# A change to a kernel

A Trainium2 kernel in raw Bass. Each change is traced through the code before it is run; then its result is given, and at the end why.

## The inputs

From the reference program:

~~~python
D_MODEL = 1024
BATCH = 1
SEQ = 512
DEPTH = 2
GRID_W = 64
CTX_LEN = 256
N_MIXERS = 2
N_FNET_LAYERS = (DEPTH + 1) // 2
N_RWKV_LAYERS = DEPTH // 2
N_VRES_LAYERS = N_RWKV_LAYERS - 1
FNET_GROUPS = 4
FNET_GROUP_DIM = D_MODEL // FNET_GROUPS
HEAD_SIZE = 64
N_HEADS = D_MODEL // HEAD_SIZE
D_DECAY_LORA = 64
D_AAA_LORA = 64
D_MV_LORA = 32
D_GATE_LORA = 128
N_DIRS = 2
N_EXPERTS = 16
D_EXPERT = 1024
CAPACITY_FACTOR = 2
NORM_EPS = 1e-6
LNX_EPS = 64e-5
CHUNK = 128
D_MIX = D_MODEL
GMLP_HEADS = 4
GMLP_HEAD_DIM = 64
GMLP_W = GMLP_HEADS * GMLP_HEAD_DIM
SSD_HEADS = 6
SSD_HEAD_DIM = 64
SSD_W = SSD_HEADS * SSD_HEAD_DIM
SSD_GROUPS = 2
SSD_STATE = 64
SSD_CONV = 4
SSD_XBC = SSD_W + 2 * SSD_GROUPS * SSD_STATE
MLA_HEADS = 6
MLA_NOPE = 64
MLA_ROPE = 32
MLA_V = 64
MLA_W = MLA_HEADS * MLA_V
MLA_Q_RANK = 384
MLA_KV_RANK = 256
ROPE_BASE = 10000.0
D_FF = 4 * D_MODEL
EPS = 1e-6
IN_WIDTHS = (2 * GMLP_W, SSD_W, SSD_XBC, SSD_HEADS, MLA_Q_RANK, MLA_KV_RANK, MLA_ROPE)
def setup_inputs(seed=0):
    out = dict(first_inputs(seed))
    for name, value in second_inputs(seed + 1).items():
        if name != "x":
            out[name + "_2"] = value
    return out
def setup_inputs(seed=0):
    import zlib
    import numpy as np
    out = dict(_drawn_inputs(seed))
    spreads = {}
    factors = {'ada_b': 3.055,
     'fnet_bo': 8.0,
     'rw_w1': 3.51,
     'rw_w2': 3.481,
     'rw_lnx_b': 8.0,
     'gmlp_v_norm_g_2': 8.0,
     'gmlp_b_s_2': 8.0,
     'ssd_conv_b_2': 2.832,
     'ssd_norm_g_2': 4.084,
     'mla_q_norm_g_2': 8.0,
     'mla_kv_norm_g_2': 8.0,
     'final_norm_g_2': 2.816}
    for name, (base, spread) in spreads.items():
        noise = np.random.default_rng([zlib.crc32(name.encode()), seed]).standard_normal(out[name].shape)
        drawn = base * np.exp(spread * noise) if base else spread * noise
        out[name] = __import__('jax').numpy.asarray(drawn.astype(out[name].dtype))
    for name, factor in factors.items():
        out[name] = (out[name] * factor).astype(out[name].dtype)
    return out
~~~

## The kernel

This version passes the check below. Parts that the changes do not touch are left out, as marked.

~~~python
import math
from contextlib import ExitStack
import numpy as np
import concourse.bass as bass
from concourse import mybir
F32 = mybir.dt.float32
F32R = mybir.dt.float32r
ALU = mybir.AluOpType
ACT = mybir.ActivationFunctionType
AX = mybir.AxisListType.X
P = 128
D = 1024
KT = D // P
TX, TC = 512, 256
TA = TX + TC
# ... lines 16 to 21 left out
CH = 64
# ... lines 23 to 25 left out
STREAMS = ("kk", "kka0", "kka1", "kd0", "kd1", "lw0", "lw1", "r", "g")
# ... lines 27 to 32 left out
    off, at = 0, {}
# ... lines 34 to 38 left out
        at[name] = off
# ... lines 40 to 127 left out
def build(nc, a, out, table):
    marks = {}
    ctx = ExitStack()
    with ctx:
        def sb(name, shape):
            return ctx.enter_context(nc.sbuf_tensor(name, shape, F32))
        def semaphore(name):
# ... lines 135 to 156 left out
        scr, scr_r = both("scr", [P, SCRW])
        ps = ctx.enter_context(nc.psum_tensor("ps", [P, 8, 512], F32))
        dram = {s: nc.dram_tensor(f"st_{s}", (P, KT, TA), F32).ap() for s in STREAMS}
# ... lines 160 to 172 left out
        sems = {
            "T": semaphore("tensor_done"), "V": semaphore("vector_done"),
            "A": semaphore("scalar_done"), "G": semaphore("pool_done"),
            "const": semaphore("constants_loaded"), "out": semaphore("output_stored"),
        }
        for i in range(NSLOT):
            sems[f"slot{i}"] = semaphore(f"weight_slot_{i}_loaded")
        for i in range(5):
            sems[f"st{i}"] = semaphore(f"stage_tile_{i}_stored_by_pool")
            sems[f"sa{i}"] = semaphore(f"stage_tile_{i}_stored_by_scalar")
        for i in range(8):
            sems[f"dk{i}"] = semaphore(f"decay_tile_{i}_stored")
        for i in range(4):
            sems[f"sg{i}"] = semaphore(f"gate_tile_{i}_stored")
        sems["wkvc"] = semaphore("scan_constants_loaded")
        for i in range(2, 7):
            sems[f"x{i}"] = semaphore(f"early_expert_weight_{i}_loaded")
        for i in range(2):
            sems[f"ld{i}"] = semaphore(f"chunk_buffer_{i}_loaded")
            for n in range(2):
                sems[f"lv{i}{n}"] = semaphore(f"values_{i}_{n}_loaded")
                sems[f"lf{i + 2 * n}"] = semaphore(f"first_values_{i + 2 * n}_loaded")
        for m in range(KT):
            sems[f"pk{m}"] = semaphore(f"bonus_operands_{m}_loaded")
            sems[f"pv{m}"] = semaphore(f"value_and_gate_{m}_loaded")
        sems["hs"] = semaphore("tokens_stored")
        for i in range(1, 4):
            sems[f"gr{i}"] = semaphore(f"token_rows_{i}_gathered")
        sems["aux"] = semaphore("stage_constants_loaded")
        sems["dft"] = semaphore("dft_tables_loaded")
        tensor_done, vector_done, scalar_done, pool_done = (sems[e] for e in "TVAG")
        inputs_in, constants_in, output_out = sems["const"], sems["aux"], sems["out"]
        count = dict.fromkeys(sems, 0)
        waited = {}
        def did(e, ins, name=None, by=1):
            count[e] += by
            if name is not None:
                assert name not in marks, name
                marks[name] = (e, count[e])
        def at(step):
            e, v = table.get(step, ("T", 1)) if not table else table[step]
            return sems[e], v
        def later(eng, step):
            e, v = table.get(step, ("T", 1)) if not table else table[step]
            fresh = waited.get((eng.engine, e), 0) < v
            if fresh:
                waited[eng.engine, e] = v
            return fresh
# ... lines 221 to 246 left out
            return ps[:, b, :]
        def tile(eng, key):
            if later(eng, key):
                eng.wait_ge(*at(key))
            return ps[:, table["bank." + key][1] if table else 0, :]
        plan = weight_plan(a)
        apart = {name: off for name, off in zip(
            [f"wg1.1.{r}.{n}" for r in range(2) for n in range(2)] + ["wd1.0.0.0"],
            (8192, 10240, 12288, 4096, 6144))}
        when = {name: i for i, (name, _) in enumerate(plan)}
        place, before, taken = {}, {}, [(-1, None)] * NSLOT
        for name, src in plan:
            if name in apart:
                place[name] = (None, tile_shape(name, src))
                continue
            s = min(range(NSLOT), key=lambda n: taken[n][0])
            assert taken[s][0] < when[name], name
            place[name], before[name] = (s, tile_shape(name, src)), taken[s][1]
            taken[s] = (when[LASTS.get(name, name)], name)
        def release(name):
            return "wf." + (name[:-3] if name[-3:] == ".hi" else name)
        def slot_free(eng, name):
            if before[name] is not None:
                if later(eng, release(before[name])):
                    eng.wait_ge(*at(release(before[name])))
        def split_high(act, name):
            s, (rows, cols) = place[name]
            n = rows // P * cols
            if later(act, "w." + name):
                act.wait_ge(*at("w." + name))
            slot_free(act, name + ".hi")
            did("A", act.activation(ring_r[:, place[name + ".hi"][0], 0:n], ring[:, s, 0:n], ACT.Copy).then_inc(scalar_done, 1), "wh." + name)
        def split_low(eng, name, e="V", done=vector_done):
            s, (rows, cols) = place[name]
            n = rows // P * cols
            if later(eng, "wh." + name):
                eng.wait_ge(*at("wh." + name))
            did(e, eng.tensor_tensor(ring_r[:, s, 0:n], ring[:, s, 0:n], ring_r[:, place[name + ".hi"][0], 0:n].bitcast(F32),
                                     ALU.subtract).then_inc(done, 1), "ws." + name)
        def split_weight(pe, name):
            if later(pe, "ws." + name):
                pe.wait_ge(*at("ws." + name))
            rows, cols = place[name][1]
            return [ring_r[:, place[w][0], 0:rows // P * cols].rearrange("p (k c) -> p k c", c=cols) for w in (name + ".hi", name)]
        def weight(pe, name, of=ring):
            if later(pe, "w." + name):
                pe.wait_ge(*at("w." + name))
            s, (rows, cols) = place[name]
            n = max(1, rows // P)
            if name in apart:
                return S(apart[name], n, cols)
            return of[0:min(P, rows), s, 0:n * cols].rearrange("p (k c) -> p k c", c=cols)
        DFT_C = S(12288, 2, 256)
        DFT_TC = S(13312, 2, 512)
        DFT_T = S(14336, 4, 2 * TX)
        block = ctx.enter_context(nc.Block())
        def wkv_first_loads(sp):
            if later(sp, f"s.kd1.{KT - 1}"):
                sp.wait_ge(*at(f"s.kd1.{KT - 1}"))
            if later(sp, "xj5.0"):
                sp.wait_ge(*at("xj5.0"))
            did("wkvc", sp.dma_start(RST, a["rst"]).then_inc(sems["wkvc"], 16), by=16)
            did("wkvc", sp.dma_start(MD[:, :, :], a["md"].rearrange("p (d c) -> p d c", d=2)).then_inc(sems["wkvc"], 16), by=16)
            did("wkvc", sp.dma_start(LM[:, :, :], a["lm"].rearrange("p (d c) -> p d c", d=2)).then_inc(sems["wkvc"], 16), "wkvc", by=16)
            for step in [f"s.{x}.{KT - 1}" for x in ("kk", "kka0", "kka1", "kd0", "kd1")] + [f"s.lw{d}.{m}" for d in range(2) for m in range(4, KT)]:
                if later(sp, step):
                    sp.wait_ge(*at(step))
            if later(sp, f"xj5.{KT - 1}"):
                sp.wait_ge(*at(f"xj5.{KT - 1}"))
            steps = list(units())
            for u, d, c, img, first in steps[0]:
                for n, s, h in chunk_streams(d, False):
                    did(f"ld{d}", sp.dma_start(LD[h, d, n, :].rearrange("p (k t) -> p k t", t=CH),
                                               dram[s][h, :, c * CH:c * CH + CH]).then_inc(sems[f"ld{d}"], 16), by=16)
                marks[f"ld{u}"] = (f"ld{d}", count[f"ld{d}"])
            if later(sp, "lg.0"):
                sp.wait_ge(*at("lg.0"))
            for m in range(4, KT):
                if later(sp, f"s.v.{m}"):
# ... lines 326 to 337 stand in the diff
                    sp.wait_ge(*at(step))
            for m in range(4, KT):
                for step in (f"s.lw1.{m}", f"s.v.{m}", f"s.r.{m}", f"s.g.{m}"):
                    if later(sp, step):
# ... lines 342 to 354 stand in the diff
                    value_loads(sp, u, d, c)
        def value_loads(eng, u, d, c):
            sem = f"lv{d}{u // 2 % 2}" if u >= 4 else f"lf{u}"
            for q in range(2):
                did(sem, eng.dma_start(SV[u // 2 % 2][d][q][rows(q), :, :],
                                       values_dram[c * CH:c * CH + CH, :].rearrange("t (j q f) -> t q j f", q=2, f=CH)[:, q]).then_inc(sems[sem], 16), by=16)
            marks[f"lv{u}"] = (sem, count[sem])
        V, A_, T_, G_ = "V", "A", "T", "G"
        def col(name, i):
            return vec[:, VEC[name] + i:VEC[name] + i + 1]
        NEXT = {"moe0": "n1", "post": "m1", "moe1": "n20", "wout0": "n30", "mlp0": "n21", "wout1": "n31", "mlp1": "end"}
        EARLY = ["m0"] + list(NEXT.values()) if STOP is None else list(NEXT.values())[:-1]
        def residual_scalar(act, tag, segs, norm, tiles=range(KT)):
            w = sum(s[1] for s in segs)
            if norm in SQUARES:
                for m in tiles:
                    if later(act, f"{tag}.x{m}"):
                        act.wait_ge(*at(f"{tag}.x{m}"))
                    for n, sq in enumerate(SQUARES[norm]):
                        scale = col("final_g", m) if n else 1.0
                        did(A_, act.activation(sq[:, m, :], X[:, m, 0:w], ACT.Square, scale=scale).then_inc(scalar_done, 1))
                    marks[f"{norm}.sq{m}"] = (A_, count[A_])
                    if norm in HIGH:
                        if later(act, f"{norm}.u{m}"):
                            act.wait_ge(*at(f"{norm}.u{m}"))
                        if norm[1] == "2":
                            slot_free(act, f"i{norm[2]}.hh.{m // 4}")
                        did(A_, act.activation(high_tile(norm, m), H[:, m, 0:TX], ACT.Copy).then_inc(scalar_done, 1), f"{HIGH[norm]}hh{m}")
                        if m in (4, 5):
                            if norm[1] == "2":
                                split_high(act, f"i{norm[2]}.cq.{m - 4}")
                            else:
                                high_weights(act, int(norm[2]), m - 4)
                return
            for m in tiles if norm in EARLY else ():
                if later(act, f"{tag}.x{m}"):
                    act.wait_ge(*at(f"{tag}.x{m}"))
                did(A_, act.activation(H[:, m, 0:w], X[:, m, 0:w], ACT.Square).then_inc(scalar_done, 1), f"{norm}.sq{m}")
        def norm_sum(dve, norm, k, w):
            if later(dve, f"{norm}.sq{k}"):
                dve.wait_ge(*at(f"{norm}.sq{k}"))
            if later(dve, f"{norm}.sq0"):
                dve.wait_ge(*at(f"{norm}.sq0"))
            if norm in SQUARES:
                for sq in SQUARES[norm]:
                    did(V, dve.tensor_tensor(sq[:, 0, :], sq[:, 0, :], sq[:, k, :], ALU.add).then_inc(vector_done, 1))
                dve.wait_ge(*own(dve, V))
                if k == KT - 1:
                    marks[f"{norm}.sum"] = (V, count[V])
                return
            did(V, dve.tensor_tensor(H[:, 0, 0:w], H[:, 0, 0:w], H[:, k, 0:w], ALU.add).then_inc(vector_done, 1))
            dve.wait_ge(*own(dve, V))
            if k == KT - 1:
                marks[f"{norm}.sum"] = (V, count[V])
        def squares_scalar(act, tag, segs):
            w = sum(s[1] for s in segs)
            for k in range(KT) if tag not in EARLY else ():
                did(A_, act.activation(H[:, k, 0:w], X[:, k, 0:w], ACT.Square).then_inc(scalar_done, 1), f"{tag}.sq{k}")
        def root_scalar(act, tag, segs):
            rs = small_rs
            for s0, sn in segs if tag in ADA_OF else ():
                if later(act, f"free.{tag}.ss{s0}"):
                    act.wait_ge(*at(f"free.{tag}.ss{s0}"))
                did(A_, act.activation(rs[:, s0:s0 + sn], NEWTON[:, 0, s0:s0 + sn], ACT.Abs_reciprocal_sqrt).then_inc(scalar_done, 1), f"root.{tag}.{s0}")
            for s0, sn in segs if tag not in ADA_OF else ():
                t = tile(act, f"{tag}.ss{s0}")
                did(A_, act.activation(rs[:, s0:s0 + sn], t[:, 0:sn], ACT.Abs_reciprocal_sqrt, bias=eps[:, 0:1], scale=1.0 / D).then_inc(scalar_done, 1), f"free.{tag}.ss{s0}")
        def shift_scalar(act, tag, segs, behind=None):
            layer, n = ADA_OF[tag]
            if later(act, f"adb.{ADA_BLOCKS * layer + 12 * n + 3}"):
                act.wait_ge(*at(f"adb.{ADA_BLOCKS * layer + 12 * n + 3}"))
            for k in range(KT):
                if later(act, f"{tag}.g{k}"):
                    act.wait_ge(*at(f"{tag}.g{k}"))
                for i, (s0, sn) in enumerate(segs):
                    did(A_, act.activation(H[:, k, s0:s0 + sn], H[:, k, s0:s0 + sn], ACT.Identity,
                                           bias=ada[:, layer, 24 * n + k, i:i + 1]).then_inc(scalar_done, 1))
                marks[f"{tag}.h{k}"] = (A_, count[A_])
                if behind:
# ... lines 434 to 469 left out
        def mean_vector(dve, norm, to, tmp=None):
# ... lines 471 to 812 left out
        def gated_high(act, j):
            steps = [f"free.pb1.{j}"]
            if j == 3:
                steps.append("ux1.11")
            if j in (4, 5):
                steps.append(release(before["yh"]))
            if j == 6:
                steps.append("free.pb1.7")
            if j == 7:
                steps.append("ux1.15")
            for step in steps:
# ... lines 824 to 1211 left out
        def moe_scalar(act, i):
# ... lines 1213 to 1227 left out
            def rounded(tt):
                did(A_, act.activation(HTH[i][tt], HT[:, tt, :], ACT.Copy).then_inc(scalar_done, 1), f"hth{i}.{tt}")
                if i == 0:
                    did("hs", act.dma_start(tokens_dram[tt * P:tt * P + P, :], HT[:, tt, :]).then_inc(sems["hs"], 16), "hs" if tt == 5 else None, by=16)
# ... lines 1232 to 1369 left out
        def moe_pool(pool, i):
# ... lines 1371 to 1377 left out
            for q in range(1, 4) if i == 0 else ():
# ... lines 1379 to 1381 left out
                for j in range(3):
                    did(f"gr{q}", pool.indirect_dma_start(
                        TOKEN_ROWS[(q - 1) % 2][j], None, tokens_dram, bass.IndirectOffsetOnAxis(ap=INDEX[:, q - 1, j:j + 1], axis=0),
                    ).then_inc(sems[f"gr{q}"], 16), f"gr{q}" if j == 2 else None, by=16)
# ... lines 1386 to 1388 left out
            for r in (0, 32, 64, 96):
                did("aux", pool.dma_start(sel[r:r + NE, :, :], a["sel"].rearrange("e (j p) -> e j p", p=P)).then_inc(constants_in, 16), f"sel{i}" if r == 96 else None, by=16)
# ... lines 1391 to 1520 left out
        def rw_vector(dve):
# ... lines 1522 to 1590 left out
            for un in first_step:
                chunk_scan(dve, *un)
# ... lines 1593 to 1597 left out
        def stored(stream, m, s, w):
            return dram[stream][:, m, 0:w], ST[s][:, 0:w]
        def rw_scalar(act):
            def store_keys(m):
                if later(act, f"kout.{m}"):
                    act.wait_ge(*at(f"kout.{m}"))
                for s, stream in enumerate(("kk", "kka0", "kka1", "kd0", "kd1")):
                    did(f"sa{s}", act.dma_start(*stored(stream, m, s, TA)).then_inc(sems[f"sa{s}"], 16), f"s.{stream}.{m}", by=16)
# ... lines 1606 to 1683 left out
        def rw_pool(pool):
            for k in XX_POOL:
                shifted(pool, G_, pool_done, k)
            def store(stream, m, s, w, after):
                if later(pool, after):
                    pool.wait_ge(*at(after))
                did(f"st{s}", pool.dma_start(*stored(stream, m, s, w)).then_inc(sems[f"st{s}"], 16), f"s.{stream}.{m}", by=16)
            for n in range(2 * KT):
# ... lines 1692 to 1694 left out
                did(f"dk{n % 8}", pool.dma_start(dram[f"lw{d}"][:, m, :], LW[n % 8]).then_inc(sems[f"dk{n % 8}"], 16), f"s.lw{d}.{m}", by=16)
            def store_values(m):
# ... lines 1697 to 1699 left out
                did(f"st{m % 4}", pool.dma_start(values_dram.rearrange("(t p) f -> p t f", p=P)[:, 3 * h:3 * h + 3, 256 * n:256 * n + 256],
                                                 ST[m % 4][:, 0:TA].rearrange("p (t f) -> p t f", f=256)).then_inc(sems[f"st{m % 4}"], 16), f"s.v.{m}", by=16)
# ... lines 1702 to 1725 left out
        LD = H[:, :, :].rearrange("p k t -> p (k t)").rearrange("p (b s n) -> p b s n", b=2, s=6)
# ... lines 1727 to 1735 left out
        EM = [EPX[0][:, :, 0:CH], EPX[1][:, :, 1:CH + 1]]
        BK = [take_scr(KT, 2, CH) for _ in range(2)]
        MD = take_scr(2, 128)
        PT = take_scr(4, 8)
        assert off <= 12288 + 10 * TA
        off = 12288 + 10 * TA
        ZS = [take_scr(8, CH) for _ in range(2)]
        CS1 = take_scr(512)
        def csum(u):
            return CS1 if u >= 2 and u % 2 else CS0
        assert off <= 12288 + 12 * TA
        off = 12288 + 12 * TA
        LM = take_scr(2, LEVELS * CH)
        RST = take_scr(512)
        off = 0
        YA = take_scr(KT, TX)
        SV_ = [take_scr(8, CH) for _ in range(6)]
        AR = [[X[:, :, TX + 128 * d:TX + 128 * d + 128].rearrange("p k (s t) -> p k s t", s=2) for d in range(2)],
              [take_scr(KT, 2, CH) for _ in range(2)]]
        def held(n, off, *dims):
            t = ring[:, place[f"hold.{n}"][0], off:off + int(np.prod(dims))]
            return t.rearrange("p (a b) -> p a b", b=dims[1])
        NM = [[held(2 + 2 * d + l // 4, (l % 4) * 512, 8, CH) for l in range(LEVELS)] for d in range(2)]
        BKT = [held(3 + 2 * d, 1024, NE, CH) for d in range(2)]
        XI, XT, GT, QB = ([take_scr(8, CH), held(6, 512 * n, 8, CH)] for n in range(4))
        assert off == 11264
        SC = [[held(d, 0, NE, 128) for d in range(2)], [take_scr(NE, 128) for _ in range(2)]]
        assert off == 12288 + 4 * TA
        def chunk_place(b):
            return LD[:, b, 1, :].rearrange("p (j f) -> p j f", f=CH)
        SV = [[[chunk_place(q) for q in range(2)], SV_[0:2]], [SV_[2:4], SV_[4:6]]]
        def units():
            for step in range(NCH):
                pair = []
                for d in range(2):
                    s = step - NCHC
                    if s < 0:
                        c = NCHX + (step if d == 0 else NCHC - 1 - step)
                    else:
                        c = s if d == 0 else NCHX - 1 - s
                    pair.append((2 * step + d, d, c, s >= 0, s < NCHX // 2))
                yield pair
        def rows(q):
            return slice(64 * q, 64 * q + 64)
        def odd(t, q):
            return t.rearrange("p (j q) c -> p j q c", q=2)[:, :, q, :]
        def pairs(t):
            return t[:, 0:256].rearrange("p (j c) -> p j c", c=CH)
        def chunk_streams(d, img):
            lo, hi, every = slice(0, 64), slice(64, 128), slice(0, 128)
            return [(4, f"lw{d}", every), (0, f"kd{d}", lo), (3, f"kd{d}", hi), (3, f"kka{d}", lo), (0, f"kka{d}", hi),
                    (2, "kk", every)] + ([(5, "r", every)] if img else [])
        def chunk_mask(pool, un, l):
            u, d, c, img, first = un
            sc = SC[u // 2 % 2][d]
            if later(pool, f"nb{u}.3"):
                pool.wait_ge(*at(f"nb{u}.3"))
            if u >= 2:
                last = f"G{u - 2}.{l}.1" if l else f"xi{u - 2}.1.1"
                if later(pool, last):
                    pool.wait_ge(*at(last))
            did(G_, pool.tensor_tensor(
                NM[d][l], odd(sc, 1)[:, :, 0:CH],
                LM[:, d, l * CH:l * CH + CH].unsqueeze(1).to_broadcast([P, 8, CH]), ALU.mult).then_inc(pool_done, 1), f"nm{u}.{l}")
        def chunk_strict(pool, u, d, c, img, first):
            ka = odd(SC[u // 2 % 2][d], 0)[:, :, 0:CH]
            did(G_, pool.tensor_tensor(ka, ka, MD[:, d, 0:CH].unsqueeze(1).to_broadcast([P, 8, CH]), ALU.mult).then_inc(pool_done, 1), f"ka{u}")
        def chunk_rise(act, u, d, c, img, first):
            if u >= 2 and later(act, f"til{u - 2}"):
                act.wait_ge(*at(f"til{u - 2}"))
            if later(act, f"cs{u}"):
                act.wait_ge(*at(f"cs{u}"))
            did(A_, act.activation(EP[d], csum(u).rearrange("p (j t) -> p j t", t=CH), ACT.Exp).then_inc(scalar_done, 1), f"rise{u}")
        def chunk_fall(act, u, d, c, img, first):
            if u and later(act, f"til{u - 1}"):
                act.wait_ge(*at(f"til{u - 1}"))
            did(A_, act.activation(EN, csum(u), ACT.Exp, scale=-1.0).then_inc(scalar_done, 1), f"exps{u}")
        def chunk_exps(act, *un):
            chunk_rise(act, *un)
            chunk_fall(act, *un)
        def chunk_evict(act, u, d, c, img, first, groups=(0, 1)):
            sc = SC[u // 2 % 2][d]
            for g in groups:
                for q in range(2):
                    b4 = 2 * g + q
                    t = tile(act, f"A{u}.{b4}").rearrange("p (h c) -> p h c", c=128)
                    if u >= 4:
                        if later(act, f"nm{u - 4}.{LEVELS - 1}"):
                            act.wait_ge(*at(f"nm{u - 4}.{LEVELS - 1}"))
                        if later(act, f"Q{u - 4}.1"):
                            act.wait_ge(*at(f"Q{u - 4}.1"))
                    did(A_, act.activation(odd(sc[rows(1 - q), 8 * g:8 * g + 8, :], 1)[:, :, 0:CH],
                                           t[rows(1 - q), :, 0:CH], ACT.Copy).then_inc(scalar_done, 1))
                    did(A_, act.activation(odd(sc[rows(q), 8 * g:8 * g + 8, :], 0)[:, :, 0:CH],
                                           t[rows(q), :, 0:CH], ACT.Copy).then_inc(scalar_done, 1), f"nb{u}.{b4}")
                    if not img:
                        marks[f"free.A{u}.{b4}"] = (A_, count[A_])
        def v3(t):
            return t.rearrange("p (j t) -> p j t", t=CH)
        def flat(t):
            return t.rearrange("p j t -> p (j t)")
        def chunk_scan(dve, u, d, c, img, first):
            if later(dve, f"ld{u}"):
                dve.wait_ge(*at(f"ld{u}"))
            ld = LD[:, d]
            cs, lw = (csum(u), ld[:, 4, :]) if d == 0 else (csum(u)[:, ::-1], ld[:, 4, ::-1])
            read = u - 1 if u < 3 else u - 2
            if u and later(dve, f"exps{read}"):
                dve.wait_ge(*at(f"exps{read}"))
            did(V, dve.tensor_tensor_scan(cs, RST, lw, 0.0, ALU.mult, ALU.add).then_inc(vector_done, 1), f"cs{u}")
        def chunk_readers(dve, u, d, c, img, first):
            ld = LD[:, d]
            if later(dve, f"rise{u}"):
                dve.wait_ge(*at(f"rise{u}"))
            if u >= 4:
                last = f"Y{u - 4}.1" if u - 4 >= 2 * NCHC else f"Q{u - 4}.1"
                if later(dve, last):
                    dve.wait_ge(*at(last))
            r = AR[(u // 2) % 2][d]
            did(V, dve.scalar_tensor_tensor(r[:, :, 0, :], v3(ld[:, 2, :]), -1.0, EM[d], ALU.mult, ALU.mult).then_inc(vector_done, 1))
            if img:
                did(V, dve.tensor_tensor(r[:, :, 1, :], v3(ld[:, 5, :]), EP[d], ALU.mult).then_inc(vector_done, 1))
            e = CH - 1 if d == 0 else 0
            did(V, dve.tensor_copy(PT[:, u % 4, :], EP[d][:, :, e]).then_inc(vector_done, 1))
        def chunk_writers(dve, u, d, c, img, first):
            ld = LD[:, d]
            if later(dve, f"exps{u}"):
                dve.wait_ge(*at(f"exps{u}"))
            if u >= 2:
                if later(dve, f"T{u - 2}.1"):
                    dve.wait_ge(*at(f"T{u - 2}.1"))
            b = BK[d]
            for n, o in ((0, 0), (1, 3)):
                did(V, dve.tensor_tensor(b[:, :, n, :], v3(ld[:, o, :]), v3(EN), ALU.mult).then_inc(vector_done, 1), f"til{u}" if n else None)
        def chunk_tildes(dve, *un):
            chunk_readers(dve, *un)
            chunk_writers(dve, *un)
        idb = id64[:, :].unsqueeze(1).to_broadcast([P, 8, CH])
        def chunk_begin(dve, u, d, c, img, first):
            if later(dve, f"nm{u}.0"):
                dve.wait_ge(*at(f"nm{u}.0"))
            did(V, dve.tensor_tensor(NM[d][0], NM[d][0], idb, ALU.add).then_inc(vector_done, 1), f"xi{u}.0.0")
            marks[f"xi{u}.0.1"] = marks[f"xi{u}.0.0"]
            if u >= 2 and later(dve, f"G{u - 2}.{LEVELS - 1}.1"):
                dve.wait_ge(*at(f"G{u - 2}.{LEVELS - 1}.1"))
            dve.wait_ge(*own(dve, V))
            did(V, dve.transpose(flat(XT[d][:, :, :]), flat(NM[d][0])).then_inc(vector_done, 1), f"xt{u}.0.0")
            marks[f"xt{u}.0.1"] = marks[f"xt{u}.0.0"]
        def chunk_products(pe, u, d, c, img, first, groups=(0, 1)):
            bk, ar = BK[d], AR[(u // 2) % 2][d]
            if later(pe, f"til{u}"):
                pe.wait_ge(*at(f"til{u}"))
            w = 128 if img else CH
            for g in groups:
                for q in range(2):
                    b = bank(pe, f"A{u}.{2 * g + q}")
                    for n, j in enumerate(range(4 * g, 4 * g + 4)):
                        ins = pe.matmul(b[:, n * 128:n * 128 + w], bk[rows(q), j, :, :],
                                        ar[rows(q), j, :, :] if img else ar[rows(q), j, 0, :], start=True, stop=True)
                    did(T_, ins.then_inc(tensor_done, 1), f"A{u}.{2 * g + q}")
        def wkv_pool(pool):
            for pair in list(units())[1:]:
                for un in pair:
                    chunk_mask(pool, un, 0)
# ... lines 1900 to 1905 left out
        def wkv_scalar(act):
# ... lines 1907 to 1935 left out
            steps = list(units())
            for n in range(NCH + 1):
                now = steps[n] if n < NCH else []
                before = steps[n - 1] if n else []
                after = steps[n + 1] if n + 1 < NCH else []
# ... lines 1941 to 1946 left out
                factor(now, 1, 1)
                first_outputs(before, 1)
                if after:
                    chunk_rise(act, *after[0])
                    chunk_fall(act, *after[0])
                factor(now, 2, 0)
                if after:
                    chunk_rise(act, *after[1])
                factor(now, 2, 1)
                factor(now, 3, 0)
                if now:
                    keys(*now[0])
                factor(now, 3, 1)
                if now:
                    keys(*now[1])
                if after:
                    chunk_fall(act, *after[1])
                factor(now, 4, 0)
                if after:
                    chunk_evict(act, *after[0], (0,))
                factor(now, 4, 1)
                if after:
                    chunk_evict(act, *after[0], (1,))
                factor(now, 5, 0)
                if after:
                    chunk_evict(act, *after[1])
                factor(now, 5, 1)
        def wkv_vector(dve):
            did(V, dve.memset(ZS[0][:, :, :], 0.0).then_inc(vector_done, 1))
            did(V, dve.memset(ZS[1][:, :, :], 0.0).then_inc(vector_done, 1), "z0")
            def lower(u, d, c, img, first, groups=(0, 1)):
                sc = SC[u // 2 % 2][d]
                for b4 in [2 * g + q for g in groups for q in range(2)] if img else ():
                    t = tile(dve, f"A{u}.{b4}").rearrange("p (h c) -> p h c", c=128)
                    g, q = divmod(b4, 2)
                    if later(dve, f"nb{u}.{b4}"):
                        dve.wait_ge(*at(f"nb{u}.{b4}"))
                    if u >= 4 and later(dve, f"Z{u - 4}.1"):
                        dve.wait_ge(*at(f"Z{u - 4}.1"))
                    did(V, dve.tensor_tensor(odd(sc[:, 8 * g:8 * g + 8, :], q)[:, :, CH:2 * CH], t[:, :, CH:2 * CH],
                                             MD[:, d, CH:2 * CH].unsqueeze(1).to_broadcast([P, 4, CH]), ALU.mult).then_inc(vector_done, 1), f"free.A{u}.{b4}")
            def update(pair, l, g):
                for u, d, c, img, first in pair:
                    t = pairs(tile(dve, f"P{u}.{l}.{g}"))
                    x = XI[d][:, 4 * g:4 * g + 4, :]
                    x0 = NM[d][0][:, 4 * g:4 * g + 4, :] if l == 1 else x
                    did(V, dve.tensor_tensor(x, t, x0, ALU.add).then_inc(vector_done, 1), f"xi{u}.{l}.{g}")
                    marks[f"free.P{u}.{l}.{g}"] = (V, count[V])
                if pair and l < LEVELS - 1:
                    dve.wait_ge(*own(dve, V))
                    for u, d, c, img, first in pair:
                        did(V, dve.transpose(flat(XT[d][:, 4 * g:4 * g + 4, :]),
                                             flat(XI[d][:, 4 * g:4 * g + 4, :])).then_inc(vector_done, 1), f"xt{u}.{l}.{g}")
            begun = {c: u for pair in units() for u, d, c, img, first in pair if img and first}
            def outputs(pair, g):
                for u, d, c, img, first in pair:
                    if img and not first:
                        t = pairs(tile(dve, f"Y{u}.{g}"))
                        if later(dve, f"free.Y{begun[c]}.{g}"):
                            dve.wait_ge(*at(f"free.Y{begun[c]}.{g}"))
                        y = YA[:, 4 * g:4 * g + 4, c * CH:c * CH + CH]
                        did(V, dve.tensor_tensor(y, t, y, ALU.add).then_inc(vector_done, 1), f"free.Y{u}.{g}")
            def states(pair, g):
                for u, d, c, img, first in pair:
                    t = pairs(tile(dve, f"Z{u}.{g}"))
                    z = ZS[d][:, 4 * g:4 * g + 4, :]
                    did(V, dve.tensor_tensor(z, t, z, ALU.add).then_inc(vector_done, 1), f"free.Z{u}.{g}")
            def decay(pair):
                dve.wait_ge(*own(dve, V))
                for u, d, c, img, first in pair:
                    z = ZS[d][:, :, :]
                    did(V, dve.tensor_tensor(z, z, PT[:, u % 4, :].unsqueeze(2).to_broadcast([P, 8, CH]), ALU.mult).then_inc(vector_done, 1), f"zn{u}")
            steps = list(units())
            for n in range(NCH + 1):
                now = steps[n] if n < NCH else []
                before = steps[n - 1] if n else []
                after = steps[n + 1] if n + 1 < NCH else []
                if n and now:
                    chunk_begin(dve, *now[1])
# ... lines 2026 to 2037 stand in the diff
                if before and now:
                    decay(before)
                update(now, 2, 1)
                if after:
                    chunk_readers(dve, *after[0])
                update(now, 3, 0)
                if after:
                    chunk_writers(dve, *after[0])
                update(now, 3, 1)
                if after:
                    chunk_readers(dve, *after[1])
                update(now, 4, 0)
                if after:
                    chunk_writers(dve, *after[1])
                    lower(*after[0], (0,))
                update(now, 4, 1)
                if after:
                    lower(*after[0], (1,))
                if after:
                    lower(*after[1], (0,))
                update(now, 5, 0)
                if after:
                    lower(*after[1], (1,))
                    chunk_begin(dve, *after[0])
        def wkv_tensor(pe):
            def each(g):
                return [(j, q, slice((j % 4) * CH, (j % 4) * CH + CH)) for j in range(4 * g, 4 * g + 4) for q in range(2)]
            def factor(pair, l, g):
                both = []
                for u, d, c, img, first in pair:
                    if later(pe, f"nm{u}.{l}"):
                        pe.wait_ge(*at(f"nm{u}.{l}"))
                    b = bank(pe, f"G{u}.{l}.{g}")
                    if later(pe, f"xt{u}.{l - 1}.{g}"):
                        pe.wait_ge(*at(f"xt{u}.{l - 1}.{g}"))
                    both.append((u, d, b))
                for j in range(4 * g, 4 * g + 4):
                    o = slice((j % 4) * CH, (j % 4) * CH + CH)
                    for u, d, b in both:
                        for q in range(2):
                            ins = pe.matmul(b[rows(q ^ d), o], NM[d][l][rows(q), j, :], XT[d][rows(q), j, :],
                                            start=True, stop=True)
                        if j == 4 * g + 3:
                            did(T_, ins.then_inc(tensor_done, 1), f"G{u}.{l}.{g}")
            def update(pair, l, g):
                for u, d, c, img, first in pair:
                    x = NM[d][0] if l == 1 else XI[d]
                    b = bank(pe, f"P{u}.{l}.{g}")
                    if later(pe, f"free.G{u}.{l}.{g}"):
                        pe.wait_ge(*at(f"free.G{u}.{l}.{g}"))
                    if later(pe, f"xi{u}.{l - 1}.{g}"):
                        pe.wait_ge(*at(f"xi{u}.{l - 1}.{g}"))
                    for j, q, o in each(g):
                        ins = pe.matmul(b[rows(q), o], GT[d][rows(q), j, :], x[rows(q), j, :],
                                        start=True, stop=True)
                    did(T_, ins.then_inc(tensor_done, 1), f"P{u}.{l}.{g}")
            def keys(u, d, c, img, first):
                for q in range(2):
                    b = bank(pe, f"T{u}.{q}")
                    for j in range(8):
                        ins = pe.transpose(b[:, j * CH:j * CH + CH], BK[d][rows(q), j, :, :], ident[rows(q), rows(q)])
                    did(T_, ins.then_inc(tensor_done, 1), f"T{u}.{q}")
            def right_ready(u):
                if later(pe, f"lv{u}"):
                    pe.wait_ge(*at(f"lv{u}"))
                for step in [f"ka{u}", f"zn{u - 2}" if u >= 2 else "z0"]:
                    if later(pe, step):
                        pe.wait_ge(*at(step))
            ybank = {}
            def right_side_and_reads(pair):
                for u, d, c, img, first in pair:
                    ar, sc, sv = AR[(u // 2) % 2][d], SC[u // 2 % 2][d], SV[u // 2 % 2][d]
                    right_ready(u)
                    b = bank(pe, f"Q{u}.0")
                    if img:
                        ybank[u, 0] = y = bank(pe, f"Y{u}.0")
                        pinned.add((nbank[0] - 1) % 8)
                    for j in range(4):
                        o = slice(j * CH, j * CH + CH)
# ... lines 2117 to 2186 left out
            steps = list(units())
            for n in range(NCH + 1):
                now = steps[n] if n < NCH else []
                before = steps[n - 1] if n else []
                after = steps[n + 1] if n + 1 < NCH else []
# ... lines 2192 to 2244 left out
        def post_key(sp, m):
            for n, stream in enumerate(("r", "kd0", "kd1")):
                did(f"pk{m}", sp.dma_start(POK[m][n], dram[stream][:, m, 0:TX]).then_inc(sems[f"pk{m}"], 16), by=16)
            marks[f"pk.{m}"] = (f"pk{m}", count[f"pk{m}"])
        def post_keys(sp):
            for u in (2 * NCH - 2, 2 * NCH - 1):
                if later(sp, f"til{u}"):
                    sp.wait_ge(*at(f"til{u}"))
# ... lines 2253 to 2256 left out
        def post_loads(sp):
            def values(m):
                did(f"pv{m}", sp.dma_start(POV[m][0].rearrange("p (t f) -> p t f", f=P),
                                           values_dram[0:TX, m * P:m * P + P].rearrange("(t p) f -> p t f", p=P)).then_inc(sems[f"pv{m}"], 16), by=16)
                did(f"pv{m}", sp.dma_start(POV[m][1], dram["g"][:, m, 0:TX]).then_inc(sems[f"pv{m}"], 16), by=16)
# ... lines 2262 to 2413 left out
        def mla_pool(pool, l):
            did("aux", pool.dma_start(TR[HR, 0, :], a["rope"][:, 0:TX]).then_inc(constants_in, 16), by=16)
            did("aux", pool.dma_start(TR[HS_, 0, :], a["rope"][:, TX:2 * TX]).then_inc(constants_in, 16), by=16)
            did("aux", pool.dma_start(NEG, a["neg"]).then_inc(constants_in, 16), by=16)
            did("aux", pool.dma_start(SM6, a["sm6"]).then_inc(constants_in, 16), by=16)
            did("aux", pool.dma_start(small[0:6, 72:74], a["sm6"][:, 0:2]).then_inc(constants_in, 16), by=16)
            did("aux", pool.dma_start(CAU2, a["caus"]).then_inc(constants_in, 16), by=16)
            did("aux", pool.dma_start(GBC, a["vng"][l]).then_inc(constants_in, 16), by=16)
            did("aux", pool.dma_start(GB, a["gbs"][l].rearrange("p (m t) -> p m t", t=P)).then_inc(constants_in, 16), by=16)
            for n in range(2):
                did("aux", pool.dma_start(WST[n], a["wsT"][l][2 * n:2 * n + 2].rearrange("h s t -> s h t")).then_inc(constants_in, 16), by=16)
# ... lines 2425 to 2714 left out
        def mix_pool(pool, l):
            did("aux", pool.dma_start(scr[0:6, 8192:8960], a["sel6"]).then_inc(constants_in, 16), by=16)
            did("aux", pool.dma_start(RS6, a["rst128"]).then_inc(constants_in, 16), f"ssd2{l}", by=16)
# ... lines 2718 to 3218 left out
        def _(sp):
            def load(dst, src, name):
                did("const", sp.dma_start(dst, src).then_inc(inputs_in, 16), by=16)
# ... lines 3222 to 3230 left out
            for name, src in plan:
# ... lines 3232 to 3244 left out
                if name in apart:
# ... lines 3246 to 3248 left out
                    did(f"x{apart[name] // 2048}", sp.dma_start(S(apart[name], SLOT), tiled).then_inc(sems[f"x{apart[name] // 2048}"], 16), "w." + name, by=16)
# ... lines 3250 to 3258 left out
                did(f"slot{i}", sp.dma_start(dst, part).then_inc(sems[f"slot{i}"], 16), "w." + name, by=16)
                if name == f"ada.{ADA_HEAD[1] - 1}":
                    for t, nm in ((DFT_C, "dftC"), (DFT_TC, "dftTc"), (DFT_T, "dftT")):
                        did("dft", sp.dma_start(t, a[nm].rearrange("(k p) c -> p k c", p=P)).then_inc(sems["dft"], 16), by=16)
                    marks["dft"] = ("dft", count["dft"])
            for k in range(0, KT, 2):
                if later(sp, f"end.h{k + 1}"):
                    sp.wait_ge(*at(f"end.h{k + 1}"))
                did("out", sp.dma_start(out.rearrange("(k p) t -> p k t", p=P)[:, k:k + 2], H[:, k:k + 2, 0:TX]).then_inc(output_out, 16), by=16)
# ... lines 3268 to 3534 left out
~~~

## The check

Each version is built for the chip and then run in the instruction-level simulator with its race detector on. The run must end, and the outputs must be finite and agree with the reference within bounds. A version can fail by a data race, a semaphore race, a deadlock, NaN or inf, wrong values, a read of memory that it has not written, or a refusal by the build. The simulator fills memory that was never written with NaN and refuses most reads of bytes that still belong to an earlier tile.

## Change 1, to the kernel above

~~~diff
--- before.py
+++ after.py
@@ -326,12 +326,21 @@
                     sp.wait_ge(*at(f"s.v.{m}"))
             for u, d, c, img, first in steps[0]:
                 value_loads(sp, u, d, c)
+            operand_loads(sp, steps[1])
             for m in range(KT):
                 if later(sp, f"go.{m}"):
                     sp.wait_ge(*at(f"go.{m}"))
                 did(f"sg{m % 4}", sp.dma_start(*stored("g", m, m % 4, TX)).then_inc(sems[f"sg{m % 4}"], 16), f"s.g.{m}", by=16)
             for u, d, c, img, first in steps[1]:
                 value_loads(sp, u, d, c)
+        def operand_loads(sp, step):
+            for u, d, c, img, first in step:
+                if later(sp, f"til{u - 2}"):
+                    sp.wait_ge(*at(f"til{u - 2}"))
+                for i, s, h in chunk_streams(d, img):
+                    did(f"ld{d}", sp.dma_start(LD[h, d, i, :].rearrange("p (k t) -> p k t", t=CH),
+                                               dram[s][h, :, c * CH:c * CH + CH]).then_inc(sems[f"ld{d}"], 16), by=16)
+                marks[f"ld{u}"] = (f"ld{d}", count[f"ld{d}"])
         def wkv_loads(sp):
             for step in [f"s.{x}.{KT - 1}" for x in ("kk", "kka0", "kka1", "kd0", "kd1")]:
                 if later(sp, step):
@@ -342,13 +351,8 @@
                         sp.wait_ge(*at(step))
             steps = list(units())
             for n in range(1, len(steps)):
-                for u, d, c, img, first in steps[n]:
-                    if later(sp, f"til{u - 2}"):
-                        sp.wait_ge(*at(f"til{u - 2}"))
-                    for i, s, h in chunk_streams(d, img):
-                        did(f"ld{d}", sp.dma_start(LD[h, d, i, :].rearrange("p (k t) -> p k t", t=CH),
-                                                   dram[s][h, :, c * CH:c * CH + CH]).then_inc(sems[f"ld{d}"], 16), by=16)
-                    marks[f"ld{u}"] = (f"ld{d}", count[f"ld{d}"])
+                if n >= 2:
+                    operand_loads(sp, steps[n])
                 for u, d, c, img, first in steps[n] if n >= 2 else ():
                     if later(sp, f"Z{u - 4}.1"):
                         sp.wait_ge(*at(f"Z{u - 4}.1"))
@@ -2026,12 +2030,11 @@
                 update(before, 5, 1)
                 if after:
                     chunk_scan(dve, *after[0])
+                    chunk_scan(dve, *after[1])
                 outputs(before, 0)
                 update(now, 1, 0)
                 outputs(before, 1)
                 update(now, 1, 1)
-                if after:
-                    chunk_scan(dve, *after[1])
                 states(before if now else [], 0)
                 update(now, 2, 0)
                 states(before if now else [], 1)
~~~

### Trace

1. The diff, hunk by hunk.
 - `wkv_first_loads`: adds `operand_loads(sp, steps[1])` between the step-0 value loads and the gate stores. It touches LD, semaphores `ld0`/`ld1`, and waits on `til0`/`til1`.
 - New `operand_loads`: holds the former inner loop, with streams from `chunk_streams`.
 - `wkv_loads`: operand loads now start at n = 2. The entry waits stay where they were, so they no longer precede the step-1 loads.
 - `wkv_vector`: `chunk_scan(dve, *after[1])` moves ahead of `outputs(before, 0)` and the level-1 updates. It touches CS1, `ld{u}` and `exps{u-2}`.

2. Which bytes do the early loads read from DRAM? NCHC = 256/64 = 4, so step 1 is a context step with `img` False, u = 2 and 3, c = 9 and 10 (NCHX = 8). `chunk_streams(d, False)` gives lw, kd, kka and kk, with no r. The first loads already waited on `s.{kk,kka0,kka1,kd0,kd1}.7` and `s.lw{d}.4..7`. The decay stores use eight semaphores `dk{n % 8}` over 16 stores, and the lw waits take in the second use of each. Every source byte has landed, so the missing `s.r` wait costs nothing here.

3. Which bytes do they write? LD is H viewed as 2 x 6 x 512. The loads fill slots 0, 2, 3 and 4 of LD[:, d]. Slot 1, the `chunk_place` home of the step-0 values, is not among the indices 4, 0, 3, 2, 5. The earlier readers of these slots are scan, readers and writers of unit u-2. All are on the vector queue at or before the increment `til{u-2}`, and `operand_loads` waits for that mark. This write-after-read closes.

4. Semaphore `ld0`: step 0 adds six DMAs, 96. Step 1 adds six more, 192. The wait for 96 sits in `chunk_scan` of unit 0, which precedes `til0` on the vector queue, and SP issues the second batch only after `til0`. No increment of the second batch can meet the first wait. `ld1` behaves the same through `til1`. For n = 2 the waits on `til2` and `til3` keep the pattern, ending at 288.

5. Moved scan, first trip n = 0: u = 3, `read = u - 2 = 1`, waiting `ld3` and `exps1`. `exps1` belongs to step 0. `csum(3)` is CS1, distinct from CS0. n = 1: u = 5 waits `exps3`, which the scalar engine issues in its trip n = 0 through `chunk_fall(act, *after[1])`, and `ld5`, which needs `til3`, written in vector trip n = 0. A late trip n has the same form: `exps{2n+1}` and `til{2n+1}` both come from trip n-1. SP issues both operand loads of a step before any of that step's value waits. At n = NCH-1, `after` is empty and no scan is issued. There is no cycle here and no CS1 overwrite, because `exps{u-2}` follows both exponentials that read CS1.

6. Could the new `til0`/`til1` wait in front of the gate stores close a loop? `go.4` presumably needs stage tile 0 back from `s.g.0`, so a loop would exist if the first tildes sat behind `go.4` on some queue. The lines that place the first tildes and the gate evictions (1593-1597 and 1606-1683) are left out. Nothing printed establishes that cycle.

7. Which waits did the step-1 loads lose? `wkv_loads` begins with waits for `s.lw1.{m}`, `s.v.{m}`, `s.r.{m}` and `s.g.{m}`, m = 4..7. Before, these stood in front of the `ld2` and `ld3` DMAs on SP. Semaphores `sg0..sg3` are each used twice, so `s.g.4..7` meant that all eight gate stores had finished reading their stage tiles. Now `ld2` is issued before the gate stores are issued at all. Who relied on the old order?

8. The gate stores read `ST[m % 4][:, 0:512]`, through `stored("g", m, m % 4, TX)`. Placement of the scratch that follows: YA takes 8*512 = 4096, `SV_` 6*512 brings 7168, AR[1] 2*1024 brings 9216, and XI/XT/GT/QB 4*512 bring 11264, matching the assert. Then SC[1] takes 2 x 16*128 = 4096 and ends at 15360 = `12288 + 4 * TA`, as asserted. SC[1] therefore covers 11264..15360. The definition of ST is left out, but offsets counted as 12288 plus multiples of TA are the size and pitch of TA-wide stage tiles, and four of them, 12288..15360, match the `m % 4` tiles of the gate stores.

9. Who first writes SC[1]? `sc = SC[u // 2 % 2][d]` gives it to u = 2 and 3. In scalar trip n = 0, `chunk_evict(act, *after[0], (0,))` copies A2 into `sc`. Its waits for u = 2 are only `tile(act, "A2.b")`; the `nm{u-4}` and `Q{u-4}` waits need u >= 4. A2 is produced after `til2`, that after `cs2` and `exps2`, and `cs2` after `ld2`. Formerly `ld2` stood behind `s.g.4..7`, so the chain led back to the finished stores. After the change it leads to `til0` and the operand DMAs alone.

10. Does another printed edge replace it? Stage-tile reuse could order stores 0..3 before `go.4..7`, but not the last four stores. `lv2` is issued after the gate stores. But `lv2` is awaited by `right_ready(2)`, after the step-1 eviction. SP still waits `s.g.4..7` at the head of `wkv_loads`, but that now gates only `ld4` onward. No printed line puts the last gate stores before the scalar writes at n = 0.

11. The early vector write to CS1 at u = 3: CS1 lies at 20992..21504, beside ZS, which is memset at the head of `wkv_vector` with no wait. It is ahead of the old point only by updates of the same trip. No new conflict is visible.

12. Weighing: LD reuse, the load semaphores and the moved scan hold. The removed ordering between the late gate-store DMAs reading ST[0..3] and the scalar eviction into SC[1] is a write-after-read with nothing between, on every schedule as far as the happens-before edges go. The stores may well finish early in time, which a race detector does not accept as order. A hang through the hidden gate evictions is a lesser possibility. The forecast is a data race on the stage tiles.

Verdict before the run: it fails with a data race (chance of passing: 27 in 100).

### Result

The version failed with a data race.

~~~text
RaceCondition: Single-core race (core 0)
WRITE(scr) without proper synchronization with prior op READ(scr) that updates gate_tile_0_stored to 32, but this WRITE only waited on gate_tile_0_stored >= 16. The prior op is SDMA packets on HWDGE queue of SP (qSPDynamicHW) engines 0,1,2,3,4,5,6,7,8,9,10,11,12,13,14,15 (#309 on engine 0).
Prior Instruction I-540 :  SP DMACopy wait:S[scalar_done]>=635 out=[dt.float32@st_g_set+3072:[[6144, 128], [1, 512]]] in=[dt.float32@scr_set+12288:[[22900, 128], [1, 512]]] queue=qSPDynamicHW mode=Copy oob_is_err=True cce_op=AluOpType.bypass single_packet=False ant_dge_precooked=True  update:S[gate_tile_0_stored]+=16
Current Instruction I-27133 : ACT Activation wait:S[tensor_done]>=544 out=[dt.float32@scr_set+1478016:[[22900, 64], [256, 4], [1, 64]]] in=[dt.float32@ps_set+265728:[[4096, 64], [128, 4], [1, 64]], 0, 1, 0] func=ActivationFunctionType.Copy  update:S[scalar_done]++1
~~~

## Trying a fix

Steps 8 to 10 found this fault. I-540 is `s.g.4`, raising `gate_tile_0_stored` to 32 and reading from 12288; I-27133 evicts `A2.2` to 12416 inside SC[1]. A repair must order `s.g.4` to `s.g.7` before units 2 and 3 write SC[1], without delaying the loads.

~~~diff
--- before.py
+++ after.py
@@ -1820,4 +1820,7 @@
         def chunk_evict(act, u, d, c, img, first, groups=(0, 1)):
             sc = SC[u // 2 % 2][d]
+            for m in range(4, KT) if u in (2, 3) else ():
+                if later(act, f"s.g.{m}"):
+                    act.wait_ge(*at(f"s.g.{m}"))
             for g in groups:
                 for q in range(2):
~~~

The scalar queue now waits for 32 on each of the four gate semaphores before its first write to SC[1], so all eight gate stores have read their tiles. No later increment of those semaphores exists. The stores need `til0`, `til1` and gate evictions, all ahead of this eviction in the failing run, so a hang is unlikely. A smaller risk is another user of the old load order, hidden in left-out lines and met only after this point. Chance of passing: 86 in 100.

The patched version passed the check.

The run confirms that the scalar waits close the race and, in the simulator, cause no hang; the patched version was not run on a chip. The patch cures the fault and keeps the early operand loads and the moved scan. It waits for more than it must: group 0 of unit 2 misses the stage tiles and need not wait, and group 1 needs only `s.g.4` and `s.g.5`. The try put all gate evictions ahead of this write. That rests partly on left-out lines: the message shows only that `s.g.4` waits for `scalar_done` of at least 635. The finished run shows that the waits are satisfied.

## Why change 1 failed

The deciding rule is in the Trainium skill's page on DMA: only the full completion count shows that a DMA is done. In the passing kernel the step-1 operand DMAs stood behind the `s.g.{m}` waits of `wkv_loads`, and the chain `ld2`, `cs2`, `til2`, `A2` carried that order to the scalar engine. A chip could store overwritten gate values; not run.

The trace in hindsight. The forecast was right, and by the real cause. Steps 7 to 10 decided it, and they hold. Step 9 quoted the group 0 call, whose columns 11264 to 12287 miss the tiles; the reported write is group 1 of the same unit. Step 8 placed ST by inference from left-out lines, and the message's `scr_set+12288` confirms tile 0. Step 6 left a possible hang on unprinted lines; the patched version keeps the early `til0` and `til1` waits and finishes, which settles that doubt in the simulator.

To carry over. When loads are hoisted past waits on one queue, list every later read or write, on any engine, that inherited its order from those waits, and check each against the buffers the skipped waits protected, aliases included.
